# Attention score path reworked: per-head 32-row matmuls on a packed query tile, regrouped softmax tiles, and the V gather moved to another queue

A Trainium2 kernel in Tile, reviewed for correctness before it was run.

## The reference

~~~python
import jax, jax.numpy as jnp
from jax import lax
import numpy as np
D_MODEL = 2048
BATCH = 1
SEQ = 256
DEPTH = 2
GRID_W = 64
N_HEADS = 64
HEAD_DIM = D_MODEL // N_HEADS
WIN_H = 8
WIN_W = 16
POOL_WINDOWS = (2, 4, 8, 16)
N_GROUPS = len(POOL_WINDOWS)
GROUP_CH = D_MODEL // N_GROUPS
D_FF = ((8 * D_MODEL + 3 * 256 - 1) // (3 * 256)) * 256
PLE_DIM = 256
N_MIXERS = 2
N_ATTN = (DEPTH + 1) // 2
N_POOL = DEPTH // 2
RMS_EPS = 1e-6
kernel_name = "hybrid_natten_poolformer_encoder"
def rms_norm(x, g):
    xf = x.astype(jnp.float32)
    y = xf * lax.rsqrt(jnp.mean(xf * xf, axis=-1, keepdims=True) + RMS_EPS)
    return (y * g.astype(jnp.float32)).astype(x.dtype)
def neighbourhood_attention(h, w_qkv, b_qkv, w_o, rpb):
    B, S, _ = h.shape
    rows = S // GRID_W
    kh = min(WIN_H, rows)
    qkv = (h @ w_qkv + b_qkv).reshape(B, S, 3, N_HEADS, HEAD_DIM)
    q = qkv[:, :, 0] * (HEAD_DIM ** -0.5)
    k = qkv[:, :, 1]
    v = qkv[:, :, 2]
    qc = jnp.arange(GRID_W)[:, None]
    kc = jnp.arange(GRID_W)[None, :]
    c_start = jnp.clip(qc - WIN_W // 2, 0, GRID_W - WIN_W)
    col_mask = (kc >= c_start) & (kc < c_start + WIN_W)
    dc_idx = jnp.clip(kc - qc, -(WIN_W - 1), WIN_W - 1) + (WIN_W - 1)
    mask = jnp.broadcast_to(col_mask[:, None, :], (GRID_W, kh, GRID_W)).reshape(GRID_W, kh * GRID_W)
    neg = jnp.finfo(jnp.float32).min
    def row_block(r):
        r_start = jnp.clip(r - kh // 2, 0, rows - kh)
        qb = lax.dynamic_slice_in_dim(q, r * GRID_W, GRID_W, axis=1)
        kb = lax.dynamic_slice_in_dim(k, r_start * GRID_W, kh * GRID_W, axis=1)
        vb = lax.dynamic_slice_in_dim(v, r_start * GRID_W, kh * GRID_W, axis=1)
        dr_idx = r_start + jnp.arange(kh) - r + (WIN_H - 1)
        bias = rpb[:, dr_idx[None, :, None], dc_idx[:, None, :]]
        bias = bias.reshape(N_HEADS, GRID_W, kh * GRID_W).astype(jnp.float32)
        s = jnp.einsum('bqhd,bkhd->bhqk', qb, kb).astype(jnp.float32) + bias[None]
        s = jnp.where(mask[None, None], s, neg)
        pr = jax.nn.softmax(s, axis=-1).astype(vb.dtype)
        return jnp.einsum('bhqk,bkhd->bqhd', pr, vb)
    o = lax.map(row_block, jnp.arange(rows))
    o = jnp.transpose(o, (1, 0, 2, 3, 4)).reshape(B, S, N_HEADS * HEAD_DIM)
    return o @ w_o
def multiscale_pool(h, w_pool, scale):
    B, S, D = h.shape
    hf = h.astype(jnp.float32)
    csum = jnp.concatenate([jnp.zeros((B, 1, D), jnp.float32), lax.cumsum(hf, axis=1)], axis=1)
    csum = csum.reshape(B, S + 1, N_GROUPS, GROUP_CH)
    t = jnp.arange(S)
    means = []
    for g, w in enumerate(POOL_WINDOWS):
        lo = jnp.clip(t - w // 2, 0, S)
        hi = jnp.clip(t + w - w // 2, 0, S)
        cnt = (hi - lo).astype(jnp.float32)
        cg = csum[:, :, g]
        seg = jnp.take(cg, hi, axis=1) - jnp.take(cg, lo, axis=1)
        means.append(seg / cnt[None, :, None])
    pooled = jnp.stack(means, axis=2)
    mixed = (pooled - hf.reshape(B, S, N_GROUPS, GROUP_CH)).astype(h.dtype)
    out = jnp.einsum('bsgc,gce->bsge', mixed, w_pool).reshape(B, S, D)
    return out * scale
def swiglu(h, w_gate, w_up, w_down):
    return (jax.nn.silu(h @ w_gate) * (h @ w_up)) @ w_down
def setup_inputs(seed: int = 0) -> dict:
    key = jax.random.key(seed)
    ks = jax.random.split(key, 24)
    f32 = jnp.float32
    nrm = lambda k, shape, s: jax.random.normal(k, shape, f32) * s
    gain = lambda k, shape: 1.0 + 0.01 * jax.random.normal(k, shape, f32)
    return {
        "x": nrm(ks[0], (BATCH, SEQ, D_MODEL), 1.0),
        "p": nrm(ks[1], (DEPTH, BATCH, SEQ, PLE_DIM), 1.0),
        "attn_norm_g": gain(ks[2], (N_ATTN, D_MODEL)),
        "w_qkv": nrm(ks[3], (N_ATTN, D_MODEL, 3 * D_MODEL), D_MODEL ** -0.5),
        "b_qkv": nrm(ks[4], (N_ATTN, 3 * D_MODEL), 0.01),
        "w_o": nrm(ks[5], (N_ATTN, D_MODEL, D_MODEL), D_MODEL ** -0.5),
        "rpb": nrm(ks[6], (N_ATTN, N_HEADS, 2 * WIN_H - 1, 2 * WIN_W - 1), 0.1),
        "pool_norm_g": gain(ks[7], (N_POOL, D_MODEL)),
        "w_pool": nrm(ks[8], (N_POOL, N_GROUPS, GROUP_CH, GROUP_CH), GROUP_CH ** -0.5),
        "pool_scale": 1.0 + 0.1 * jax.random.normal(ks[9], (N_POOL, D_MODEL), f32),
        "ffn_norm_g": gain(ks[10], (DEPTH, D_MODEL)),
        "w_gate": nrm(ks[11], (DEPTH, D_MODEL, D_FF), D_MODEL ** -0.5),
        "w_up": nrm(ks[12], (DEPTH, D_MODEL, D_FF), D_MODEL ** -0.5),
        "w_down": nrm(ks[13], (DEPTH, D_FF, D_MODEL), D_FF ** -0.5),
        "ple_norm_g": gain(ks[14], (DEPTH, D_MODEL)),
        "w_ple_gate": nrm(ks[15], (DEPTH, D_MODEL, D_MODEL), D_MODEL ** -0.5),
        "b_ple_gate": nrm(ks[16], (DEPTH, D_MODEL), 0.01),
        "w_ple_proj": nrm(ks[17], (DEPTH, PLE_DIM, D_MODEL), PLE_DIM ** -0.5),
        "final_norm_g": gain(ks[18], (D_MODEL,)),
    }
def reference(x, p, attn_norm_g, w_qkv, b_qkv, w_o, rpb, pool_norm_g, w_pool, pool_scale,
              ffn_norm_g, w_gate, w_up, w_down, ple_norm_g, w_ple_gate, b_ple_gate,
              w_ple_proj, final_norm_g):
    for i in range(DEPTH):
        j = i // N_MIXERS
        if i % N_MIXERS == 0:
            x = x + neighbourhood_attention(rms_norm(x, attn_norm_g[j]), w_qkv[j], b_qkv[j], w_o[j], rpb[j])
        else:
            x = x + multiscale_pool(rms_norm(x, pool_norm_g[j]), w_pool[j], pool_scale[j])
        x = x + swiglu(rms_norm(x, ffn_norm_g[i]), w_gate[i], w_up[i], w_down[i])
        gate = jax.nn.sigmoid(rms_norm(x, ple_norm_g[i]) @ w_ple_gate[i] + b_ple_gate[i])
        x = x + (p[i] @ w_ple_proj[i]) * gate
    return rms_norm(x, final_norm_g)
_first_inputs = setup_inputs
def setup_inputs(seed=0):
    import zlib
    import numpy as np
    out = dict(_first_inputs(seed))
    spreads = {}
    factors = {'attn_norm_g': 8.0,
     'b_qkv': 5.772,
     'rpb': 2.96,
     'pool_norm_g': 8.0,
     'ffn_norm_g': 6.747,
     'ple_norm_g': 8.0,
     'b_ple_gate': 8.0,
     'final_norm_g': 5.669}
    for name, (base, spread) in spreads.items():
        noise = np.random.default_rng([zlib.crc32(name.encode()), seed]).standard_normal(out[name].shape)
        drawn = base * np.exp(spread * noise) if base else spread * noise
        out[name] = __import__('jax').numpy.asarray(drawn.astype(out[name].dtype))
    for name, factor in factors.items():
        out[name] = (out[name] * factor).astype(out[name].dtype)
    return out
_narrow_inputs = setup_inputs
def setup_inputs(seed=0):
    out = dict(_narrow_inputs(seed))
    wider = {'pool_norm_g': 12.0,
     'ffn_norm_g': 3.3,
     'ple_norm_g': 12.0,
     'w_ple_gate': 3.33,
     'b_ple_gate': 12.0,
     'final_norm_g': 6.38}
    for name, times in wider.items():
        mean = out[name].mean()
        out[name] = (mean + times * (out[name] - mean)).astype(out[name].dtype)
    return out
_drawn_inputs = setup_inputs
def setup_inputs(seed=0):
    import zlib
    import numpy as np
    out = dict(_drawn_inputs(seed))
    spreads = {}
    factors = {'ple_norm_g': 64.0, 'w_ple_gate': 7.333, 'b_ple_gate': 64.0}
    for name, (base, spread) in spreads.items():
        noise = np.random.default_rng([zlib.crc32(name.encode()), seed]).standard_normal(out[name].shape)
        drawn = base * np.exp(spread * noise) if base else spread * noise
        out[name] = __import__('jax').numpy.asarray(drawn.astype(out[name].dtype))
    for name, factor in factors.items():
        out[name] = (out[name] * factor).astype(out[name].dtype)
    return out
~~~

## The kernel before

This version passed the check below.

~~~python
from contextlib import ExitStack
import concourse.bass as bass
import concourse.tile as tile
from concourse import mybir
from concourse._compat import with_exitstack
from concourse.masks import make_identity
F32 = mybir.dt.float32
F32R = mybir.dt.float32r
AF = mybir.ActivationFunctionType
ALU = mybir.AluOpType
AX = mybir.AxisListType
P = 128
D = 2048
NP = D // 256
S = 256
D_FF = 5632
NF = D_FF // 512
HALVES = (6, 5)
HD = 32
GRID_W = 64
PLE = 256
EPS = 1e-6
WINDOWS = (2, 4, 8, 16)
KEY_LO = (0, 8, 24, 32)
RUN = 133
NEG = -1.0e30
LOOK = 2
URGENT = 150
G_ATTN, G_POOL, G_FFN, G_PLE, G_OUT, B_Q, B_K, B_PLE, S_POOL = 0, 16, 32, 64, 96, 112, 128, 144, 176
N_COLS = 192
def reversed_last(v):
    step, n = v.ap[-1]
    return bass.AP(
        tensor=v.tensor, offset=v.offset + step * (n - 1), ap=[list(d) for d in v.ap[:-1]] + [[-step, n]]
    )
class Weights:
    def __init__(self, tc, ctx, raw_bufs, half_bufs):
        self.nc = tc.nc
        self.raw = ctx.enter_context(tc.tile_pool(name="w_raw", bufs=raw_bufs))
        half = ctx.enter_context(tc.tile_pool(name="w_half", bufs=1))
        self.half, self.slots = half, half_bufs
        for what in ("wh", "wl"):
            for n in range(half_bufs):
                half.tile([P, 8], F32, tag=f"skew_{what}{n}", name=f"skew_{what}{n}")
                half.tile([P, 1024], F32R, tag=f"{what}{n}", name=f"first_{what}{n}")
        self.list, self.at, self.made, self.loaded, self.cut = [], 0, [], [], 0
    def add(self, key, src, cuts=1):
        self.list.append((key, src, cuts))
    def load(self, pieces=None):
        i = len(self.loaded) - (self.cut > 0)
        key, src, cuts = self.list[i]
        nk, n = src.shape[1], src.shape[2]
        if self.cut == 0:
            self.loaded.append(self.raw.tile([P, 2048], F32, tag="raw", name=f"raw_{i}"))
        rv = self.loaded[i][:, : nk * n].rearrange("p (k n) -> p k n", n=n)
        c = nk // cuts
        for u in range(self.cut, cuts if pieces is None else self.cut + pieces):
            self.nc.sync.dma_start(rv[:, u * c : (u + 1) * c], src[:, u * c : (u + 1) * c])
            self.cut = (u + 1) % cuts
    def make(self):
        i = len(self.made)
        key, src, cuts = self.list[i]
        nk, n = src.shape[1], src.shape[2]
        if len(self.loaded) == i:
            self.load()
        raw, self.loaded[i] = self.loaded[i], None
        parts = []
        m = nk * n // 2
        pieces = max(1, cuts // 2)
        for h in range(2):
            slot = (2 * i + h) % self.slots
            wh = self.half.tile([P, 1024], F32R, tag=f"wh{slot}", name=f"wh_{i}_{h}")[:, :m]
            wl = self.half.tile([P, 1024], F32R, tag=f"wl{slot}", name=f"wl_{i}_{h}")[:, :m]
            for u in range(pieces):
                z = slice(u * m // pieces, (u + 1) * m // pieces)
                r = raw[:, h * m + z.start : h * m + z.stop]
                self.nc.scalar.copy(wh[:, z], r)
                self.nc.vector.tensor_tensor(wl[:, z], r, wh[:, z].bitcast(F32), ALU.subtract)
            parts.append((wh.rearrange("p (k n) -> p k n", n=n), wl.rearrange("p (k n) -> p k n", n=n)))
        self.made.append((key, parts))
    def get(self, key):
        while len(self.made) < min(self.at + 1 + LOOK, len(self.list)):
            self.make()
        k, parts = self.made[self.at]
        assert k == key, (k, key)
        self.made[self.at] = None
        self.at += 1
        return parts
class Side:
    def __init__(self):
        self.q = []
    def add(self, f, after=0):
        self.q.append([after, f])
    def step(self):
        if self.q:
            if self.q[0][0] > 0:
                self.q[0][0] -= 1
            else:
                self.q.pop(0)[1]()
    def drain(self):
        while self.q:
            self.q.pop(0)[1]()
@with_exitstack
def tile_encoder(
    ctx: ExitStack,
    tc: tile.TileContext,
    xT, pT, w_qkv, b_qkv, w_o, rpb, w_pool, w_gate, w_up, w_down, w_ple_gate, w_ple_proj,
    vectors, inv_cnt, col_mask, out,
):
    nc = tc.nc
    lead = ctx.enter_context(tc.tile_pool(name="lead", bufs=1))
    ones = lead.tile([P, P], F32, name="ones")
    cols = lead.tile([P, N_COLS], F32, name="cols")
    ident = lead.tile([P, P], F32, name="ident")
    tiny = lead.tile([P, 32], F32, name="tiny")
    half_neg, warm = tiny[:, 0:2], tiny[:, 2:4]
    W = Weights(tc, ctx, 3, 4)
    side = Side()
    const = ctx.enter_context(tc.tile_pool(name="const", bufs=1))
    at_pool = ctx.enter_context(tc.tile_pool(name="at_pool", bufs=8))
    small = ctx.enter_context(tc.tile_pool(name="small", bufs=2))
    work = ctx.enter_context(tc.tile_pool(name="work", bufs=2))
    ps = ctx.enter_context(tc.tile_pool(name="ps", bufs=3, space=bass.MemoryType.PSUM))
    pt = ctx.enter_context(tc.tile_pool(name="pt", bufs=2, space=bass.MemoryType.PSUM))
    def acc(name):
        return ps.tile([P, 2, 512], F32, tag="acc", name=name)
    def tmp_ps(name):
        return pt.tile([P, 512], F32, tag="tp", name=name)
    def urgent():
        return tc.high_priority(URGENT)
    def block(w, k0, nk, c0, n):
        return w[k0 : k0 + nk * P, c0 : c0 + n].rearrange("(k p) n -> p k n", p=P)
    def ff_chunks(h):
        return range(0, HALVES[0]) if h == 0 else range(HALVES[0], NF)
    def list_weights():
        for g in range(4):
            for kind in range(3):
                for kc in range(4):
                    W.add(
                        ("qkv", g, kind, kc), block(w_qkv[0], kc * 512, 4, kind * D + g * 512, 512),
                        4 if (g, kind, kc) in ((0, 0, 0), (0, 0, 1)) else 1,
                    )
            if g > 0:
                for c in range(4):
                    W.add(("wo", g - 1, c), block(w_o[0], (g - 1) * 512, 4, c * 512, 512))
        for c in range(4):
            W.add(("wo", 3, c), block(w_o[0], 3 * 512, 4, c * 512, 512))
        for i in range(2):
            if i == 1:
                for g in range(4):
                    W.add(("pool", g), block(w_pool[0, g], 0, 4, 0, 512))
                for hh in range(2):
                    W.add(("proj", 1, hh), block(w_ple_proj[1], 0, 2, hh * 1024, 1024))
            for h in range(2):
                for j in ff_chunks(h):
                    for m in range(2):
                        for kc in range(4):
                            W.add(("ff", i, j, m, kc), block((w_gate, w_up)[m][i], kc * 512, 4, j * 512, 512))
                for c in range(4):
                    for j in ff_chunks(h):
                        W.add(("down", i, j, c), block(w_down[i], j * 512, 4, c * 512, 512))
            if i == 0:
                for hh in range(2):
                    W.add(("proj", 0, hh), block(w_ple_proj[0], 0, 2, hh * 1024, 1024))
            for c in range(3 if i == 1 else 4):
                for kc in range(4):
                    W.add(("ple", i, c, kc), block(w_ple_gate[i], kc * 512, 4, c * 512, 512))
            if i == 1:
                for f in range(12, 16):
                    W.add(("plast", f), block(w_ple_gate[1], 0, 16, f * P, P))
    list_weights()
    nc.gpsimd.memset(ones, 1.0)
    nc.scalar.activation(warm, ones[:, 0:2], AF.Exp)
    nc.scalar.dma_start(cols, vectors)
    xp = [const.tile([P, 2, S], F32, name=f"x_{q}") for q in range(NP)]
    xv = xT.rearrange("(k p) s -> p k s", p=P)
    for q in range(NP):
        nc.sync.dma_start(xp[q], xv[:, 2 * q : 2 * q + 2, :])
        if q < 4:
            W.load(2)
        elif q == 5:
            W.load()
    make_identity(nc, ident)
    nc.gpsimd.memset(half_neg, -0.5)
    bq_s = cols[:, B_Q : B_Q + 16]
    nc.gpsimd.tensor_scalar_mul(bq_s, bq_s, float(HD) ** -0.5)
    for g, w in enumerate(WINDOWS):
        sg = cols[:, S_POOL + 4 * g : S_POOL + 4 * g + 4]
        nc.gpsimd.tensor_scalar_mul(sg, sg, 1.0 / w)
    taken = [4]
    def pair_of_columns():
        taken[0] += 2
        return tiny[:, taken[0] - 2 : taken[0]]
    class Norm:
        def __init__(self, name, gcol, late=0):
            self.whole = NP - late
            self.name, self.gcol = name, gcol
            self.at = [None] * NP
            self.ss = small.tile([P, 2, S], F32, tag="ss", name=f"ss_{name}")
            self.n = 0
            self.late = []
            self.rows = self.bcast = None
        def g(self, k):
            return cols[:, self.gcol + k : self.gcol + k + 1]
        def split(self, q):
            x = xp[q]
            a = at_pool.tile([P, 2, 2, S], F32R, tag="at", name=f"at_{self.name}_{q}")
            for f in range(2):
                nc.scalar.activation(a[:, f, 0, :], x[:, f, :], AF.Copy, scale=self.g(2 * q + f))
                nc.vector.scalar_tensor_tensor(
                    a[:, f, 1, :], x[:, f, :], self.g(2 * q + f), a[:, f, 0, :].bitcast(F32), ALU.mult, ALU.subtract
                )
            self.at[q] = a
        def fold(self):
            nc.gpsimd.tensor_tensor(self.ss[:, 0, :], self.ss[:, 0, :], self.ss[:, 1, :], ALU.add)
        def square(self, q, eng=None, late=False):
            if self.n == 0:
                sq = self.ss
            else:
                sq = work.tile([P, 2, S], F32, tag="sq", name=f"sq_{self.name}_{q}")
            if eng is None:
                nc.scalar.activation(sq, xp[q], AF.Square)
            else:
                eng.tensor_tensor(sq, xp[q], xp[q], ALU.mult)
            if late:
                self.late += [sq[:, 0, :], sq[:, 1, :]]
            elif self.n > 0:
                nc.gpsimd.tensor_tensor(self.ss, self.ss, sq, ALU.add)
            self.n += 1
            if self.n == self.whole and not late:
                self.fold()
        def pair(self, q, late=False):
            self.split(q)
            self.square(q, late=late)
        def square_late(self, q, f):
            sq = work.tile([P, S], F32, tag="sq", name=f"sq_{self.name}_{q}_{f}")
            nc.vector.tensor_tensor(sq, xp[q][:, f, :], xp[q][:, f, :], ALU.mult)
            self.late.append(sq)
        def rms(self):
            sums = [tmp_ps(f"sum_{self.name}_{t}") for t in range(2)]
            parts = [self.ss[:, 0, :]] + self.late
            for n, s in enumerate(parts):
                for t in range(2):
                    nc.tensor.matmul(
                        sums[t][:, 0:2], lhsT=s[:, t * P : (t + 1) * P], rhs=ones[:, 0:2],
                        start=(n == 0), stop=(n == len(parts) - 1),
                    )
            ms = pair_of_columns()
            for t in range(2):
                nc.vector.tensor_scalar(ms[:, t : t + 1], sums[t][:, 0:1], 1.0 / D, EPS, ALU.mult, ALU.add)
            self.rows = pair_of_columns()
            nc.gpsimd.tensor_tensor(self.rows, ms, half_neg, ALU.pow)
        def spread(self, copy=True):
            b = tmp_ps(f"bps_{self.name}")
            for t in range(2):
                row = self.rows[:, t : t + 1].broadcast_to([P, P])
                nc.tensor.matmul(b[:, t * P : (t + 1) * P], lhsT=row, rhs=ident, start=True, stop=True)
            self.bps = b[:, :S]
            if not copy:
                return
            self.bcast = small.tile([P, S], F32, tag="rstd_b", name=f"rstd_b_{self.name}")
            nc.scalar.copy(self.bcast, b[:, :S])
        def queue(self, a=2, b=2):
            side.add(self.rms, a)
            side.add(self.spread, b)
        def over(self, n):
            return self.bcast.unsqueeze(1).broadcast_to([P, n, S])
    def product(accs, acts, parts, first, last, nk=4):
        per = nk // 2
        for i, a in enumerate(accs):
            for k in range(nk):
                wh, wl = parts[k // per]
                v = acts(k)
                for f in range(2):
                    c = slice((2 * i + f) * P, (2 * i + f + 1) * P)
                    nc.tensor.matmul(
                        a[:, f, :], lhsT=wh[:, k % per, c], rhs=v.rearrange("p a s -> p (a s)"),
                        start=(first and k == 0), stop=False,
                    )
                    nc.tensor.matmul(
                        a[:, f, :S], lhsT=wl[:, k % per, c], rhs=v[:, 0, :], start=False,
                        stop=(last and k == nk - 1),
                    )
            side.step()
    def product_once(outs, acts, parts, first, last, nk=4):
        per = nk // 2
        for f, o in enumerate(outs):
            c = slice(f * P, (f + 1) * P)
            for k in range(nk):
                wh, wl = parts[k // per]
                v = acts(k)
                for n, (w, h) in enumerate(((wh, 0), (wh, 1), (wl, 0))):
                    nc.tensor.matmul(
                        o, lhsT=w[:, k % per, c], rhs=v[:, h, :], start=(first and k == 0 and n == 0),
                        stop=(last and k == nk - 1 and n == 2),
                    )
            if f % 2 == 1:
                side.step()
    def first_halves(accs):
        return [a[:, f, :S] for a in accs for f in range(2)]
    def joined(a, pool, name, tag="join"):
        lo = work.tile([P, 2, S], F32, tag="lo", name=f"lo_{name}")
        nc.scalar.copy(lo, a[:, :, S:])
        s = pool.tile([P, 2, S], F32, tag=tag, name=f"join_{name}")
        nc.vector.tensor_tensor(s, a[:, :, :S], lo, ALU.add)
        return s
    def add_to_x(q, a, once=False):
        nc.vector.tensor_tensor(xp[q], xp[q], a[:, :, :S], ALU.add)
        if once:
            return
        nc.vector.tensor_tensor(xp[q], xp[q], a[:, :, S:], ALU.add)
    def of(tiles, base=0):
        return lambda k: tiles[base + k // 2][:, k % 2]
    def attention(nxt):
        es = ExitStack()
        apo = es.enter_context(tc.tile_pool(name="attn_o", bufs=2))
        ap3 = es.enter_context(tc.tile_pool(name="attn3", bufs=8))
        ap2 = es.enter_context(tc.tile_pool(name="attn2", bufs=2))
        ap_ = es.enter_context(tc.tile_pool(name="attn", bufs=1))
        aps = es.enter_context(tc.tile_pool(name="attn_s", bufs=2))
        mask = aps.tile([P, 2, 32], F32, bufs=1, name="mask")
        nc.gpsimd.dma_start(mask, col_mask)
        norm = Norm("attn", G_ATTN)
        norm.split(0)
        W.make()
        for q in (1, 2, 3):
            norm.split(q)
        W.make()
        for q in (4, 5, 6, 7):
            norm.split(q)
        for q in (0, 2, 4, 6):
            side.add(lambda q=q: (norm.square(q), norm.square(q + 1)))
        side.add(norm.rms, 3)
        side.add(norm.spread)
        qz = []
        for f in range(4):
            z = ap_.tile([P, 4, S], F32, name=f"qz_{f}")
            nc.gpsimd.memset(z, 0.0)
            qz.append(z)
        kT = [None] * 4
        rb_tiles, vw_tiles, oT = {}, {}, {}
        def load_bias(g):
            rb = ap_.tile([P, 16, RUN], F32, tag="rb", name=f"rb_{g}")
            for blk in range(2):
                for r in range(4):
                    start = (7 - r) * 31 - 8 - 8 * blk
                    src = bass.AP(
                        tensor=rpb.tensor, offset=rpb.offset + g * 16 * 465 + start,
                        ap=[[1, 16], [465, 16], [1, RUN]],
                    )
                    p0 = blk * 64 + r * 16
                    nc.gpsimd.dma_start(rb[p0 : p0 + 16], src)
            rb_tiles[g] = rb
        def qk(g, kind):
            accs = [acc(f"qk_{g}_{kind}_{i}") for i in range(2)]
            for kc in range(4):
                product(accs, of(norm.at, 2 * kc), W.get(("qkv", g, kind, kc)), kc == 0, kc == 3)
                if kind == 1 and kc == 0:
                    load_bias(g)
            if norm.bcast is None:
                side.drain()
            for i in range(2):
                sm = joined(accs[i], ap_, f"qk_{g}_{kind}_{i}", "qk_sum")
                nc.vector.tensor_tensor(sm, sm, norm.over(2), ALU.mult)
                for f2 in range(2):
                    f = 2 * i + f2
                    b = g * 4 + f
                    if kind == 0:
                        for j in range(4):
                            pr = slice(j * HD, (j + 1) * HD)
                            nc.scalar.activation(
                                qz[f][pr, j, :].rearrange("p (b r c) -> p r b c", b=4, r=4),
                                reversed_last(sm[pr, f2, :].rearrange("p (r b c) -> p r b c", r=4, b=4)), AF.Identity,
                                bias=bq_s[pr, b : b + 1], scale=float(HD) ** -0.5,
                            )
                    else:
                        kt_ = ap_.tile([P, S], F32, tag=f"kT{f}", name=f"kT_{g}_{f}")
                        nc.scalar.activation(kt_, sm[:, f2, :], AF.Identity, bias=cols[:, B_K + b : B_K + b + 1])
                        kT[f] = kt_
        def v_proj(g):
            vb = ap_.tile([P, 512], F32, tag="vb", name=f"vb_{g}")
            nc.gpsimd.dma_start(vb, b_qkv[0, 2 * D + g * 512 : 2 * D + (g + 1) * 512].partition_broadcast(P))
            a = acc(f"v_{g}")
            for kc in range(4):
                parts = W.get(("qkv", g, 2, kc))
                for k in range(4):
                    wh, wl = parts[k // 2]
                    act = norm.at[2 * kc + k // 2][:, k % 2]
                    first, last = kc == 0 and k == 0, kc == 3 and k == 3
                    for t in range(2):
                        hi, lo = act[:, 0, t * P : (t + 1) * P], act[:, 1, t * P : (t + 1) * P]
                        nc.tensor.matmul(a[:, t, :], lhsT=hi, rhs=wh[:, k % 2, :], start=first, stop=False)
                        nc.tensor.matmul(a[:, t, :], lhsT=hi, rhs=wl[:, k % 2, :], start=False, stop=False)
                        nc.tensor.matmul(a[:, t, :], lhsT=lo, rhs=wh[:, k % 2, :], start=False, stop=last)
                    if k % 2 == 1:
                        side.step()
            v = ap_.tile([P, 2, 512], F32, tag="v", name=f"v_{g}")
            for t in range(2):
                nc.vector.scalar_tensor_tensor(v[:, t, :], a[:, t, :], norm.rows[:, t : t + 1], vb, ALU.mult, ALU.add)
            vw = ap_.tile([P, 4, 512], F32, tag="vw", name=f"vw_{g}")
            for b in range(4):
                for r in range(4):
                    s0 = (r % 2) * 64 + KEY_LO[b]
                    nc.sync.dma_start(vw[r * 32 : (r + 1) * 32, b, :], v[s0 : s0 + 32, r // 2, :])
            vw_tiles[g] = vw
        probs = {}
        def scores(g, f, pr):
            rb = rb_tiles[g]
            bm = ap2.tile([P, 4, 4, 32], F32, tag="bm", name=f"bm_{g}_{f}_{pr}")
            off = 8 if pr == 0 else 0
            base = rb[:, f * 4 : f * 4 + 4, off : off + 1]
            for j in range(4):
                w1 = bass.AP(tensor=base.tensor, offset=base.offset + j * RUN, ap=[list(base.ap[0]), [31, 4], [1, 32]])
                nc.gpsimd.tensor_tensor(bm[:, j], w1, mask[:, pr : pr + 1, :].broadcast_to([P, 4, 32]), ALU.add)
            sp = tmp_ps(f"s_{g}_{f}_{pr}")
            for j in range(4):
                for blk in range(2):
                    b = 2 * pr + blk
                    kv = kT[f].rearrange("p (r c) -> p r c", r=4)[:, :, KEY_LO[b] : KEY_LO[b] + 32]
                    nc.tensor.matmul(
                        sp[blk * 64 : blk * 64 + 64, j * P : (j + 1) * P], lhsT=qz[f][:, j, b * 64 : (b + 1) * 64],
                        rhs=kv, start=True, stop=True,
                    )
            s = ap3.tile([P, 4, P], F32, tag="prob", name=f"p_{g}_{f}_{pr}")
            nc.vector.tensor_tensor(
                s, sp.rearrange("p (j k) -> p j k", j=4), bm.rearrange("p j a b -> p j (a b)"), ALU.add
            )
            mx = aps.tile([P, 4], F32, tag="mx", name=f"mx_{g}_{f}_{pr}")
            nc.vector.tensor_reduce(mx, s, AX.X, ALU.max, negate=True)
            sm = aps.tile([P, 4], F32, tag="sm", name=f"sm_{g}_{f}_{pr}")
            for j in range(4):
                nc.scalar.activation(
                    s[:, j, :], s[:, j, :], AF.Exp, bias=mx[:, j : j + 1], accum_out=sm[:, j : j + 1]
                )
            rc = aps.tile([P, 4], F32, tag="rc", name=f"rc_{g}_{f}_{pr}")
            nc.vector.reciprocal(rc, sm)
            nc.gpsimd.tensor_tensor(s, s, rc.unsqueeze(2).broadcast_to([P, 4, P]), ALU.mult)
            probs[f, pr] = s
        prob_ts = {}
        def prob_t(g, f, pr):
            s = probs.pop((f, pr))
            tp = tmp_ps(f"ptp_{g}_{f}_{pr}")
            for j in range(4):
                nc.tensor.transpose(tp[:, j * P : (j + 1) * P], s[:, j, :], ident)
            o = ap2.tile([P, 4, P], F32, tag="ptT", bufs=3, name=f"pT_{g}_{f}_{pr}")
            nc.scalar.copy(o, tp.rearrange("p (j k) -> p j k", j=4))
            prob_ts[f, pr] = o
        def attend(g, f):
            op = tmp_ps(f"o_{g}_{f}")
            for pr in range(2):
                pv = prob_ts.pop((f, pr))
                for blk in range(2):
                    b = 2 * pr + blk
                    for j in range(4):
                        h = f * 4 + j
                        nc.tensor.matmul(
                            op[j * HD : (j + 1) * HD, b * 64 : (b + 1) * 64],
                            lhsT=vw_tiles[g][:, b, h * HD : (h + 1) * HD], rhs=pv[:, j, blk * 64 : blk * 64 + 64],
                            start=True, stop=True,
                        )
            o = oT[g][f // 2]
            src = reversed_last(op[:, :S].rearrange("p (b r c) -> p r b c", b=4, r=4))
            hi = o[:, f % 2, 0, :].rearrange("p (r b c) -> p r b c", r=4, b=4)
            lo = o[:, f % 2, 1, :].rearrange("p (r b c) -> p r b c", r=4, b=4)
            nc.scalar.copy(hi, src)
            nc.vector.tensor_tensor(lo, src, hi.bitcast(F32), ALU.subtract)
        def queue_scores(g):
            for f in range(4):
                side.add(lambda f=f: (scores(g, f, 0), scores(g, f, 1)), 1)
        def queue_attend(g):
            oT[g] = [apo.tile([P, 2, 2, S], F32R, tag=f"oT{i}", name=f"oT_{g}_{i}") for i in range(2)]
            def task(f):
                if f < 4:
                    prob_t(g, f, 0)
                if f > 0:
                    attend(g, f - 1)
                if f < 4:
                    prob_t(g, f, 1)
            for f in range(5):
                side.add(lambda f=f: task(f), 2 if f == 0 else 0)
        def out_proj(g):
            for c in range(4):
                accs = [acc(f"wo_{g}_{c}_{i}") for i in range(2)]
                if g == 3:
                    product_once(first_halves(accs), of(oT[g]), W.get(("wo", g, c)), True, True)
                else:
                    product(accs, of(oT[g]), W.get(("wo", g, c)), True, True)
                with urgent():
                    for i in range(2):
                        add_to_x(2 * c + i, accs[i], g == 3)
                        if g == 3:
                            nxt.pair(2 * c + i)
        for g in range(4):
            qk(g, 0)
            qk(g, 1)
            side.drain()
            queue_scores(g)
            v_proj(g)
            side.drain()
            queue_attend(g)
            if g > 0:
                out_proj(g - 1)
        side.drain()
        out_proj(3)
        es.close()
    def gate(i, j, norm):
        accs = [acc(f"ff_{i}_{j}_0_{q}") for q in range(2)]
        for kc in range(4):
            product(accs, of(norm.at, 2 * kc), W.get(("ff", i, j, 0, kc)), kc == 0, kc == 3)
        return accs
    def ffn(i, norm, nxt, begun=None):
        es = ExitStack()
        ht_pool = es.enter_context(tc.tile_pool(name=f"ht_{i}", bufs=2 * HALVES[0]))
        fw = es.enter_context(tc.tile_pool(name=f"fw_{i}", bufs=2))
        ht = {}
        def hidden(j):
            gates = []
            for m in range(2):
                if m == 0:
                    accs = begun if j == 0 and begun is not None else gate(i, j, norm)
                else:
                    accs = [acc(f"ff_{i}_{j}_{m}_{q}") for q in range(2)]
                    for kc in range(4):
                        product(accs, of(norm.at, 2 * kc), W.get(("ff", i, j, m, kc)), kc == 0, kc == 3)
                if norm.bcast is None:
                    side.drain()
                for q in range(2):
                    s = joined(accs[q], fw, f"ff_{i}_{j}_{m}_{q}", f"ff{m}{q}")
                    nc.vector.tensor_tensor(s, s, norm.over(2), ALU.mult)
                    if m == 0:
                        nc.scalar.activation(s, s, AF.Silu)
                        gates.append(s)
                        continue
                    nc.vector.tensor_tensor(s, s, gates[q], ALU.mult)
                    h = ht_pool.tile([P, 2, 2, S], F32R, tag="ht", name=f"ht_{i}_{j}_{q}")
                    nc.scalar.copy(h[:, :, 0, :], s)
                    nc.vector.tensor_tensor(h[:, :, 1, :], s, h[:, :, 0, :].bitcast(F32), ALU.subtract)
                    ht[2 * j + q] = h
        for h in range(2):
            js = list(ff_chunks(h))
            for j in js:
                hidden(j)
            for c in range(4):
                accs = [acc(f"dn_{i}_{h}_{c}_{q}") for q in range(2)]
                for j in js:
                    product(accs, of(ht, 2 * j), W.get(("down", i, j, c)), j == js[0], j == js[-1])
                with urgent():
                    for q in range(2):
                        add_to_x(2 * c + q, accs[q])
                        if h == 1:
                            nxt.pair(2 * c + q)
        es.close()
    def project_p(i, between=None):
        raw = pp_pool.tile([P, 2, S], F32, tag="p_raw", name=f"p_{i}")
        nc.gpsimd.dma_start(raw, pT[i].rearrange("(k p) s -> p k s", p=P))
        a = pp_pool.tile([P, 2, 2, S], F32R, tag="p_split", name=f"p_split_{i}")
        nc.scalar.copy(a[:, :, 0, :], raw)
        nc.vector.tensor_tensor(a[:, :, 1, :], raw, a[:, :, 0, :].bitcast(F32), ALU.subtract)
        pp = []
        for hh in range(2):
            if hh == 1 and between is not None:
                between()
            parts = W.get(("proj", i, hh))
            for c in range(2):
                sub = [tuple(w[:, :, c * 512 : (c + 1) * 512] for w in h) for h in parts]
                accs = [acc(f"pp_{i}_{hh}_{c}_{q}") for q in range(2)]
                product_once(first_halves(accs), lambda k: a[:, k], sub, True, True, nk=2)
                with urgent():
                  for q in range(2):
                    t = pp_pool.tile([P, 2, S], F32, tag=f"pp{len(pp)}", name=f"pp_{i}_{len(pp)}")
                    nc.scalar.copy(t, accs[q][:, :, :S])
                    pp.append(t)
        return pp
    def ple(i, norm, pp, nxt):
        es = ExitStack()
        pw = es.enter_context(tc.tile_pool(name=f"pw_{i}", bufs=2))
        def sigmoid(z, k):
            b = B_PLE + i * 16 + k
            nc.scalar.activation(z, z, AF.Sigmoid, bias=cols[:, b : b + 1])
        for c in range(3 if i == 1 else 4):
            accs = [acc(f"pl_{i}_{c}_{q}") for q in range(2)]
            for kc in range(4):
                product(accs, of(norm.at, 2 * kc), W.get(("ple", i, c, kc)), kc == 0, kc == 3)
            if norm.bcast is None:
                side.drain()
            with urgent():
              for u in range(2):
                q = 2 * c + u
                z = joined(accs[u], pw, f"pl_{i}_{q}", f"z{u}")
                nc.vector.tensor_tensor(z, z, norm.over(2), ALU.mult)
                for f in range(2):
                    sigmoid(z[:, f, :], 2 * q + f)
                nc.vector.tensor_tensor(z, z, pp[q], ALU.mult)
                nc.vector.tensor_tensor(xp[q], xp[q], z, ALU.add)
                if i == 0:
                    nxt.pair(q, late=(q >= nxt.whole))
                else:
                    nxt.square(q)
                    scale_out(q)
        if i == 1:
            for k in range(12, 16):
                q, f = k // 2, k % 2
                a = acc(f"pl_{i}_ft_{k}")[:, 0, :S]
                product_once([a], of(norm.at), W.get(("plast", k)), True, True, nk=16)
                z = pw.tile([P, S], F32, tag="z_ft", name=f"z_ft_{k}")
                nc.vector.tensor_tensor(z, a, norm.bcast, ALU.mult)
                sigmoid(z, k)
                nc.vector.tensor_tensor(z, z, pp[q][:, f, :], ALU.mult)
                nc.vector.tensor_tensor(xp[q][:, f, :], xp[q][:, f, :], z, ALU.add)
                if k == 13:
                    nxt.square(q)
                    scale_out(q)
                if q == 7:
                    nxt.square_late(q, f)
        es.close()
    def scale_out(q):
        for f in range(2):
            k = G_OUT + 2 * q + f
            nc.gpsimd.tensor_scalar_mul(xp[q][:, f, :], xp[q][:, f, :], cols[:, k : k + 1])
    def prepare_pool(mp):
        counts = mp.tile([P, 4, S], F32, name="counts")
        nc.gpsimd.dma_start(counts, inv_cnt.partition_broadcast(P))
        bands = []
        for g, w in enumerate(WINDOWS):
            half = w // 2
            n = mp.tile([P, 1, S], F32, tag="n", bufs=2, name=f"n_{g}")
            nc.gpsimd.memset(n, float(w))
            for t0, t1 in ((0, 8), (S - 8, S)):
                nc.vector.reciprocal(n[:, 0, t0:t1], counts[:, g, t0:t1])
            one = mp.tile([P, 2, S], F32, tag="one", bufs=2, name=f"one_{g}")
            diag = mp.tile([P, 2, S], F32, tag="diag", bufs=2, name=f"diag_{g}")
            nc.gpsimd.memset(one, 1.0)
            for t in range(2):
                nc.gpsimd.affine_select(
                    out=one[:, t, :], in_=one[:, t, :], compare_op=ALU.is_ge, fill=0.0, base=t * P + half,
                    pattern=[[-1, S]], channel_multiplier=1,
                )
                nc.gpsimd.affine_select(
                    out=one[:, t, :], in_=one[:, t, :], compare_op=ALU.is_ge, fill=0.0, base=half - 1 - t * P,
                    pattern=[[1, S]], channel_multiplier=-1,
                )
                nc.gpsimd.affine_select(
                    out=diag[:, t, :], in_=n[:, 0, :], compare_op=ALU.is_equal, fill=0.0, base=t * P,
                    pattern=[[-1, S]], channel_multiplier=1,
                )
            nc.gpsimd.tensor_tensor(one, one, diag, ALU.subtract)
            band = mp.tile([P, 2, S], F32R, name=f"band_{g}")
            nc.scalar.copy(band, one)
            bands.append(band)
        return counts, bands
    def pool_mixer(norm, nxt, counts, bands):
        es = ExitStack()
        mp = es.enter_context(tc.tile_pool(name="mixed", bufs=2))
        def project(g):
            a = acc(f"pm_{g}")
            parts = W.get(("pool", g))
            for k in range(4):
                wh, wl = parts[k // 2]
                act = norm.at[2 * g + k // 2][:, k % 2]
                for t in range(2):
                    hi, lo = act[:, 0, t * P : (t + 1) * P], act[:, 1, t * P : (t + 1) * P]
                    nc.tensor.matmul(a[:, t, :], lhsT=hi, rhs=wh[:, k % 2, :], start=(k == 0), stop=False)
                    nc.tensor.matmul(a[:, t, :], lhsT=hi, rhs=wl[:, k % 2, :], start=False, stop=False)
                    nc.tensor.matmul(a[:, t, :], lhsT=lo, rhs=wh[:, k % 2, :], start=False, stop=(k == 3))
                if k % 2 == 1:
                    side.step()
            return a
        def halves(g, a):
            zh = mp.tile([P, 2, 512], F32R, tag="zh", name=f"zh_{g}")
            zl = mp.tile([P, 2, 512], F32R, tag="zl", name=f"zl_{g}")
            with urgent():
                for t in range(2):
                    row = norm.rows[:, t : t + 1]
                    nc.scalar.activation(zh[:, t, :], a[:, t, :], AF.Copy, scale=row)
                    nc.vector.scalar_tensor_tensor(
                        zl[:, t, :], a[:, t, :], row, zh[:, t, :].bitcast(F32), ALU.mult, ALU.subtract
                    )
            return zh, zl
        def mix(g, z):
            w = WINDOWS[g]
            half = w // 2
            a = acc(f"mix_{g}")
            for c in range(4):
                o = a[:, c // 2, (c % 2) * S : (c % 2 + 1) * S]
                for n, (t, h) in enumerate(((0, 0), (0, 1), (1, 0), (1, 1))):
                    nc.tensor.matmul(
                        o, lhsT=z[h][:, t, c * P : (c + 1) * P], rhs=bands[g][:, t, :], start=(n == 0), stop=(n == 3)
                    )
            side.step()
            with urgent():
                v = a.rearrange("p b (f s) -> p (b f) s", f=2)
                for t0, t1 in ((0, half), (S - half + 1, S)):
                    if t1 > t0:
                        inv = counts[:, g : g + 1, t0:t1].broadcast_to([P, 4, t1 - t0])
                        nc.vector.scalar_tensor_tensor(
                            v[:, :, t0:t1], v[:, :, t0:t1], float(w), inv, ALU.mult, ALU.mult
                        )
                for u in range(2):
                    q = 2 * g + u
                    for f in range(2):
                        k = S_POOL + 2 * q + f
                        nc.vector.scalar_tensor_tensor(
                            xp[q][:, f, :], v[:, 2 * u + f, :], cols[:, k : k + 1], xp[q][:, f, :], ALU.mult, ALU.add
                        )
                    nxt.pair(q)
        first = [project(g) for g in range(3)]
        side.drain()
        z = halves(0, first[0])
        z1 = halves(1, first[1])
        mix(0, z)
        z = halves(2, first[2])
        mix(1, z1)
        z1 = halves(3, project(3))
        mix(2, z)
        pp = project_p(1, lambda: mix(3, z1))
        begun = gate(1, 0, nxt)
        es.close()
        return pp, begun
    n_f0 = Norm("f0", G_FFN)
    attention(n_f0)
    pp_pool = ctx.enter_context(tc.tile_pool(name="pp", bufs=1))
    n_f0.queue()
    n_p0 = Norm("p0", G_PLE)
    ffn(0, n_f0, n_p0)
    pp0 = project_p(0)
    n_p0.queue(1, 1)
    n_m = Norm("m", G_POOL, late=1)
    n_f1 = Norm("f1", G_FFN + 16)
    with tc.tile_pool(name="mix", bufs=1) as mp:
        ready = prepare_pool(mp)
        ple(0, n_p0, pp0, n_m)
        side.add(n_m.rms, 3)
        pp1, begun = pool_mixer(n_m, n_f1, *ready)
    n_f1.queue(1, 1)
    n_p1 = Norm("p1", G_PLE + 16)
    ffn(1, n_f1, n_p1, begun)
    n_p1.queue()
    n_o = Norm("o", G_OUT, late=1)
    ple(1, n_p1, pp1, n_o)
    n_o.rms()
    n_o.spread(copy=False)
    ov = out.rearrange("(k p) s -> p k s", p=P)
    for q in range(NP):
        for f in range(2) if q in (0, 7) else (slice(0, 2),):
            x = xp[q][:, f, :]
            if q == 7:
                nc.vector.scalar_tensor_tensor(x, x, n_o.g(2 * q + f), n_o.bps, ALU.mult, ALU.mult)
            elif q == 0:
                nc.vector.tensor_tensor(x, x, n_o.bps, ALU.mult)
            else:
                nc.vector.tensor_tensor(x, x, n_o.bps.unsqueeze(1).broadcast_to([P, 2, S]), ALU.mult)
            if q == 0:
                (nc.sync if f == 0 else nc.scalar).dma_start(ov[:, f, :], x)
        if q > 0:
            (nc.sync if q % 2 == 1 else nc.scalar).dma_start(ov[:, 2 * q : 2 * q + 2, :], xp[q])
_WEIGHTS = ["w_qkv", "b_qkv", "w_o", "rpb", "w_pool", "w_gate", "w_up", "w_down", "w_ple_gate", "w_ple_proj"]
def _layout(inputs):
    import numpy as np
    given = {
        "xT": np.ascontiguousarray(np.asarray(inputs["x"])[0].T),
        "pT": np.ascontiguousarray(np.asarray(inputs["p"])[:, 0].transpose(0, 2, 1)),
    }
    for name in _WEIGHTS:
        given[name] = np.ascontiguousarray(inputs[name])
    vec = [inputs[n] for n in ("attn_norm_g", "pool_norm_g", "ffn_norm_g", "ple_norm_g", "final_norm_g")]
    vec += [np.asarray(inputs["b_qkv"])[0, : 2 * D], inputs["b_ple_gate"], inputs["pool_scale"]]
    flat = np.concatenate([np.asarray(v).reshape(-1, P) for v in vec])
    given["vectors"] = np.ascontiguousarray(flat.T)
    return given
def _shape_constants():
    import numpy as np
    t = np.arange(S)
    inv = np.zeros((4, S), np.float32)
    for g, w in enumerate(WINDOWS):
        lo, hi = np.clip(t - w // 2, 0, S), np.clip(t + w - w // 2, 0, S)
        inv[g] = np.float32(1.0) / (hi - lo).astype(np.float32)
    mask = np.zeros((2, 4, 16, 2, 32), np.float32)
    for blk in range(2):
        for pr in range(2):
            b = 2 * pr + blk
            c = 16 * b + 15 - np.arange(16)
            c0 = np.clip(c - 8, 0, GRID_W - 16)
            kc = KEY_LO[b] + np.arange(32)
            ok = (kc[None] >= c0[:, None]) & (kc[None] < c0[:, None] + 16)
            mask[blk, :, :, pr, :] = np.where(ok, np.float32(0.0), np.float32(NEG))[None]
    return {"inv_cnt": inv, "col_mask": mask.reshape(P, 2, 32)}
def kernel(**inputs):
    import numpy as _np
    import concourse.bacc as _bacc
    import concourse.tile as _tile
    from concourse import mybir as _mybir
    from concourse.bass_utils import run_bass_kernel_spmd as _run
    nc = _bacc.Bacc("TRN2", target_bir_lowering=False, num_devices=1)
    arrays, args = {}, []
    given = _layout(inputs)
    given.update(_shape_constants())
    for name, a in given.items():
        arrays[f"in_{name}_dram"] = a
        args.append(nc.dram_tensor(f"in_{name}_dram", a.shape, _mybir.dt.from_np(a.dtype), kind="ExternalInput").ap())
    args.append(nc.dram_tensor("out_0_dram", (D, S), _mybir.dt.float32, kind="ExternalOutput").ap())
    with _tile.TileContext(nc) as tc:
        tile_encoder(tc, *args)
    r = _run(nc, [arrays], core_ids=[0])
    return _np.ascontiguousarray(r.results[0]["out_0_dram"].T)[None]
~~~

## The change

The zero-padded query tiles are replaced by one packed `qT` tile per four heads. Each head's scores are then computed as a 32-row matmul on its own row group of the PE array. The four heads of a block write four different PSUM banks, so neighbouring matmuls can overlap. Softmax tiles now hold two heads by two column-block pairs, `attend` indexes them accordingly, and the PSUM evacuations are given higher priority. The V gather DMAs move to the scalar queue, away from the weight stream.

~~~diff
--- before.py
+++ after.py
@@ -331,14 +331,9 @@
         for q in (0, 2, 4, 6):
             side.add(lambda q=q: (norm.square(q), norm.square(q + 1)))
         side.add(norm.rms, 3)
         side.add(norm.spread)
-        qz = []
-        for f in range(4):
-            z = ap_.tile([P, 4, S], F32, name=f"qz_{f}")
-            nc.gpsimd.memset(z, 0.0)
-            qz.append(z)
-        kT = [None] * 4
+        qT, kT = [None] * 4, [None] * 4
         rb_tiles, vw_tiles, oT = {}, {}, {}
         def load_bias(g):
             rb = ap_.tile([P, 16, RUN], F32, tag="rb", name=f"rb_{g}")
             for blk in range(2):
@@ -365,15 +360,15 @@
                 for f2 in range(2):
                     f = 2 * i + f2
                     b = g * 4 + f
                     if kind == 0:
-                        for j in range(4):
-                            pr = slice(j * HD, (j + 1) * HD)
-                            nc.scalar.activation(
-                                qz[f][pr, j, :].rearrange("p (b r c) -> p r b c", b=4, r=4),
-                                reversed_last(sm[pr, f2, :].rearrange("p (r b c) -> p r b c", r=4, b=4)), AF.Identity,
-                                bias=bq_s[pr, b : b + 1], scale=float(HD) ** -0.5,
-                            )
+                        qt_ = ap_.tile([P, S], F32, tag=f"qT{f}", name=f"qT_{g}_{f}")
+                        nc.scalar.activation(
+                            qt_.rearrange("p (b r c) -> p r b c", b=4, r=4),
+                            reversed_last(sm[:, f2, :].rearrange("p (r b c) -> p r b c", r=4, b=4)), AF.Identity,
+                            bias=bq_s[:, b : b + 1], scale=float(HD) ** -0.5,
+                        )
+                        qT[f] = qt_
                     else:
                         kt_ = ap_.tile([P, S], F32, tag=f"kT{f}", name=f"kT_{g}_{f}")
                         nc.scalar.activation(kt_, sm[:, f2, :], AF.Identity, bias=cols[:, B_K + b : B_K + b + 1])
                         kT[f] = kt_
@@ -394,80 +389,90 @@
                         nc.tensor.matmul(a[:, t, :], lhsT=lo, rhs=wh[:, k % 2, :], start=False, stop=last)
                     if k % 2 == 1:
                         side.step()
             v = ap_.tile([P, 2, 512], F32, tag="v", name=f"v_{g}")
-            for t in range(2):
+            with urgent():
+              for t in range(2):
                 nc.vector.scalar_tensor_tensor(v[:, t, :], a[:, t, :], norm.rows[:, t : t + 1], vb, ALU.mult, ALU.add)
             vw = ap_.tile([P, 4, 512], F32, tag="vw", name=f"vw_{g}")
             for b in range(4):
                 for r in range(4):
                     s0 = (r % 2) * 64 + KEY_LO[b]
-                    nc.sync.dma_start(vw[r * 32 : (r + 1) * 32, b, :], v[s0 : s0 + 32, r // 2, :])
+                    nc.scalar.dma_start(vw[r * 32 : (r + 1) * 32, b, :], v[s0 : s0 + 32, r // 2, :])
             vw_tiles[g] = vw
         probs = {}
-        def scores(g, f, pr):
+        def scores(g, f):
             rb = rb_tiles[g]
-            bm = ap2.tile([P, 4, 4, 32], F32, tag="bm", name=f"bm_{g}_{f}_{pr}")
-            off = 8 if pr == 0 else 0
-            base = rb[:, f * 4 : f * 4 + 4, off : off + 1]
-            for j in range(4):
-                w1 = bass.AP(tensor=base.tensor, offset=base.offset + j * RUN, ap=[list(base.ap[0]), [31, 4], [1, 32]])
-                nc.gpsimd.tensor_tensor(bm[:, j], w1, mask[:, pr : pr + 1, :].broadcast_to([P, 4, 32]), ALU.add)
-            sp = tmp_ps(f"s_{g}_{f}_{pr}")
-            for j in range(4):
+            sp = [acc(f"s_{g}_{f}_{h}") for h in range(2)]
+            for pr in range(2):
                 for blk in range(2):
                     b = 2 * pr + blk
-                    kv = kT[f].rearrange("p (r c) -> p r c", r=4)[:, :, KEY_LO[b] : KEY_LO[b] + 32]
-                    nc.tensor.matmul(
-                        sp[blk * 64 : blk * 64 + 64, j * P : (j + 1) * P], lhsT=qz[f][:, j, b * 64 : (b + 1) * 64],
-                        rhs=kv, start=True, stop=True,
-                    )
-            s = ap3.tile([P, 4, P], F32, tag="prob", name=f"p_{g}_{f}_{pr}")
-            nc.vector.tensor_tensor(
-                s, sp.rearrange("p (j k) -> p j k", j=4), bm.rearrange("p j a b -> p j (a b)"), ALU.add
-            )
-            mx = aps.tile([P, 4], F32, tag="mx", name=f"mx_{g}_{f}_{pr}")
+                    for j in range(4):
+                        rows = slice(j * HD, (j + 1) * HD)
+                        kv = kT[f][rows].rearrange("p (r c) -> p r c", r=4)[:, :, KEY_LO[b] : KEY_LO[b] + 32]
+                        nc.tensor.matmul(
+                            sp[j // 2][blk * 64 : blk * 64 + 64, j % 2, pr * P : (pr + 1) * P],
+                            lhsT=qT[f][rows, b * 64 : (b + 1) * 64], rhs=kv, start=True, stop=True,
+                        )
+            for h in range(2):
+                softmax(g, f, h, sp[h], rb)
+        def softmax(g, f, h, sp, rb):
+            bm = ap2.tile([P, 2, 2, 4, 32], F32, tag="bm", name=f"bm_{g}_{f}_{h}")
+            for j in range(2):
+                for p2 in range(2):
+                    n, off = f * 4 + h * 2 + j, 8 if p2 == 0 else 0
+                    base = rb[:, n : n + 1, off : off + 1]
+                    w1 = bass.AP(tensor=base.tensor, offset=base.offset, ap=[list(base.ap[0]), [31, 4], [1, 32]])
+                    nc.gpsimd.tensor_tensor(
+                        bm[:, j, p2], w1, mask[:, p2 : p2 + 1, :].broadcast_to([P, 4, 32]), ALU.add
+                    )
+            s = ap3.tile([P, 4, P], F32, tag="prob", name=f"p_{g}_{f}_{h}")
+            with urgent():
+                nc.vector.tensor_tensor(
+                    s.rearrange("p (j b) k -> p j (b k)", j=2), sp[:, :, :S],
+                    bm.rearrange("p j b r c -> p j (b r c)"), ALU.add,
+                )
+            mx = aps.tile([P, 4], F32, tag="mx", name=f"mx_{g}_{f}_{h}")
             nc.vector.tensor_reduce(mx, s, AX.X, ALU.max, negate=True)
-            sm = aps.tile([P, 4], F32, tag="sm", name=f"sm_{g}_{f}_{pr}")
+            sm = aps.tile([P, 4], F32, tag="sm", name=f"sm_{g}_{f}_{h}")
             for j in range(4):
                 nc.scalar.activation(
                     s[:, j, :], s[:, j, :], AF.Exp, bias=mx[:, j : j + 1], accum_out=sm[:, j : j + 1]
                 )
-            rc = aps.tile([P, 4], F32, tag="rc", name=f"rc_{g}_{f}_{pr}")
+            rc = aps.tile([P, 4], F32, tag="rc", name=f"rc_{g}_{f}_{h}")
             nc.vector.reciprocal(rc, sm)
             nc.gpsimd.tensor_tensor(s, s, rc.unsqueeze(2).broadcast_to([P, 4, P]), ALU.mult)
-            probs[f, pr] = s
+            probs[f, h] = s
         prob_ts = {}
-        def prob_t(g, f, pr):
-            s = probs.pop((f, pr))
-            tp = tmp_ps(f"ptp_{g}_{f}_{pr}")
+        def prob_t(g, f, h):
+            s = probs.pop((f, h))
+            tp = tmp_ps(f"ptp_{g}_{f}_{h}")
             for j in range(4):
                 nc.tensor.transpose(tp[:, j * P : (j + 1) * P], s[:, j, :], ident)
-            o = ap2.tile([P, 4, P], F32, tag="ptT", bufs=3, name=f"pT_{g}_{f}_{pr}")
+            o = ap2.tile([P, 4, P], F32, tag="ptT", bufs=3, name=f"pT_{g}_{f}_{h}")
             nc.scalar.copy(o, tp.rearrange("p (j k) -> p j k", j=4))
-            prob_ts[f, pr] = o
+            prob_ts[f, h] = o
         def attend(g, f):
             op = tmp_ps(f"o_{g}_{f}")
-            for pr in range(2):
-                pv = prob_ts.pop((f, pr))
-                for blk in range(2):
-                    b = 2 * pr + blk
-                    for j in range(4):
-                        h = f * 4 + j
-                        nc.tensor.matmul(
-                            op[j * HD : (j + 1) * HD, b * 64 : (b + 1) * 64],
-                            lhsT=vw_tiles[g][:, b, h * HD : (h + 1) * HD], rhs=pv[:, j, blk * 64 : blk * 64 + 64],
-                            start=True, stop=True,
-                        )
+            pv = [prob_ts.pop((f, h)) for h in range(2)]
+            for b in range(4):
+                pr, blk = b // 2, b % 2
+                for j in range(4):
+                    h = f * 4 + j
+                    nc.tensor.matmul(
+                        op[j * HD : (j + 1) * HD, b * 64 : (b + 1) * 64],
+                        lhsT=vw_tiles[g][:, b, h * HD : (h + 1) * HD],
+                        rhs=pv[j // 2][:, 2 * (j % 2) + pr, blk * 64 : blk * 64 + 64], start=True, stop=True,
+                    )
             o = oT[g][f // 2]
             src = reversed_last(op[:, :S].rearrange("p (b r c) -> p r b c", b=4, r=4))
             hi = o[:, f % 2, 0, :].rearrange("p (r b c) -> p r b c", r=4, b=4)
             lo = o[:, f % 2, 1, :].rearrange("p (r b c) -> p r b c", r=4, b=4)
             nc.scalar.copy(hi, src)
             nc.vector.tensor_tensor(lo, src, hi.bitcast(F32), ALU.subtract)
         def queue_scores(g):
             for f in range(4):
-                side.add(lambda f=f: (scores(g, f, 0), scores(g, f, 1)), 1)
+                side.add(lambda f=f: scores(g, f), 0 if f == 0 else 1)
         def queue_attend(g):
             oT[g] = [apo.tile([P, 2, 2, S], F32R, tag=f"oT{i}", name=f"oT_{g}_{i}") for i in range(2)]
             def task(f):
                 if f < 4:
@@ -476,9 +481,9 @@
                     attend(g, f - 1)
                 if f < 4:
                     prob_t(g, f, 1)
             for f in range(5):
-                side.add(lambda f=f: task(f), 2 if f == 0 else 0)
+                side.add(lambda f=f: task(f), 3 if f == 0 else 0)
         def out_proj(g):
             for c in range(4):
                 accs = [acc(f"wo_{g}_{c}_{i}") for i in range(2)]
                 if g == 3:
~~~

## The check

The check is the build for the chip, then a run in the instruction-level simulator with its race detector on. The run must end, and the outputs must be finite and agree with the reference within bounds. The ways it can end:

A. it passes
B. a data race: two accesses to the same memory (SBUF, PSUM or DRAM) that nothing orders, a PSUM bank conflict among them
C. a semaphore race: a wait that different increments can meet, or an increment or clear that is not ordered with a wait and can change what the wait sees
D. deadlock or hang: instructions wait on each other for ever, whether the build finds the cycle, the simulator stops, or the run times out
E. NaN or inf turns up in an output or on the way
F. wrong values: finite, but they differ from the reference by more than the check allows
G. a read of memory that was never written or still holds another tile's data, or an access out of bounds
H. the build refuses the kernel: no space, an operand or instruction that the hardware rules do not allow, or a check of the builder such as low-precision accumulation
I. the chip stops the program with an error

## The review, before the run

**Row tiles and PSUM banks (highest risk).** Scores now contract over 32 partitions: `lhsT=qT[f][rows, ...]` and `rhs=kv`, both starting at partition 32j. The Trainium skill's PSUM page says writes from different row tiles into one bank and quadrant collide.

- The destination is `sp[j // 2][blk * 64 : ..., j % 2, pr * P : ...]`. An `acc` tile is `[P, 2, 512]` F32, which is two banks.
- Heads j = 0..3 therefore land in sp[0] bank 0, sp[0] bank 1, sp[1] bank 0 and sp[1] bank 1. One bank only ever sees one row tile.
- A later `f` reuses those banks only after the DVE add has read them, and Tile orders that reuse.

**PSUM coverage.** Each bank receives partitions 0-63 and 64-127 (`blk`) and columns 0-127 and 128-255 (`pr`). The add reads `sp[:, :, :S]`, which is exactly that area. Every matmul is `start=True, stop=True`, so clearing written bits loses no partial sum.

**Slots of `acc` (3 slots, 6 banks; `pt` has the other 2).**
- `v_proj` writes `v_g` first, at k = 0, and holds it to the end.
- Eight `side.step()` calls fall inside `v_proj`. The score tasks run at steps 1, 3, 5 and 7, each taking two `acc` tiles, so the peak is exactly 3.
- `f+1` needs the slots of `f`. Their release depends on the DVE add, which needs `bm`, hence `rb` and `mask`, plus a `prob` slot. None of these depends on `v_g` finishing.
- `v_g` outlives later tiles of its tag. A strict rotation would block on it, but slots come from a free pool.

**Other slots.**
- `prob`: 8 tiles per group for 8 bufs. `side.drain()` before `queue_scores(g)` has emitted every transpose of group g-1.
- `ptT`: at most (f-1,0), (f-1,1) and (f,0) are live, for 3 bufs.
- `qT{f}`, `kT{f}`, `rb` and `vw` have one buf each, and their readers are all emitted before the next group's first write.
- Delaying attend by 3 steps still fits. `out_proj` gives 8 steps, and the five tasks run at steps 4 to 8.

**Layout.**
- Row `j*32` of `qT[f]` is head 4f+j, as `qz[f][pr, j]` was. The free order `(b r c)` and the column reversal are unchanged.
- `s.rearrange("p (j b) k -> p j (b k)", j=2)` puts head j%2, pair pr at index 2*(j%2)+pr. `attend` reads `pv[j // 2][:, 2 * (j % 2) + pr, blk * 64 : ...]`, which matches.
- `tensor_reduce` and Exp still work on one 128-key row per index.

**Bias.** `n = f*4 + h*2 + j` selects the head, and `off` is 8 for pair 0 as before. The largest index is 8 + 93 + 31 = 132, below `RUN` = 133. The mask uses `p2`, and `bm[:, j, p2]` has the same order as `s`.

**V path.** The sixteen `nc.scalar.dma_start` calls read `v` after its DVE write and fill all of `vw`. Only the issuing queue changed, and Tile supplies the waits. `with urgent()` changes priority, not dependencies.

**Uninitialised data.** Dropping the `qz` memset is safe because no zero padding is read any more. The single activation writes all 128 partitions and all 256 columns of `qt_`.

**Numerics.** The old padding contributed exact zeros, so the fp32 scores are the same products. SBUF use falls by about 12 KiB per partition.

**Build rules.** The place that deserves the least trust is the fp32 matmul at row group 96 with a 64-wide column tile. The skill's TensorE page lists row positions 0/32/64/96 and shows row and column tiling composing. The earlier kernel already placed fp32 matmul outputs at partition 96 in `attend`, and `lhsT` and `rhs` share a start partition here.

Chances: A 87%, B 2%, C 1%, D 3%, E 1%, F 2%, G 1%, H 3%, I 0%.

Forecast: A

## The result

The version passed the check. It also gave the right result on a Trainium2 chip.

## Why

The version passed the check and gave the right result on a Trainium2 chip. No run with a part left out is shown, so every broken variant named below is not run.

**Row tiles against banks.** The old kernel put four heads into one bank, `sp[..., j * P : (j + 1) * P]`. It could do so because `qz` was zero-padded and every matmul used all 128 rows. The new matmuls use `rows = slice(j * HD, (j + 1) * HD)`, so heads j = 0..3 are four different row tiles.

The destination `sp[j // 2][blk * 64 : blk * 64 + 64, j % 2, pr * P : (pr + 1) * P]` sends them to two `[P, 2, 512]` tiles of two banks each. That makes four banks, each written by one row tile within a block. Keeping the old one-bank destination with the new 32-row operands would let different row tiles write one bank and quadrant at once, the collision the review describes.

**Three `acc` slots.** `v_g` takes one slot at its first matmul and keeps it until the DVE write of `v` has read it. The score tasks carry delays of 0, 1, 1, 1, so they run at steps 1, 3, 5 and 7 of the eight in `v_proj`. Each takes two slots, which makes three in all.

In code order, the scores of block f come first, then the adds in `softmax` that read them, then the scores of block f+1. For its `acc` slots, block f+1 therefore waits on reads placed before it. Those adds need `bm` and a `prob` slot, not the end of `v_g`.

In code order, moving the add into a later side task than the next block's scores would ask for more than three live tiles. Strict rotation would also have handed the second block the slot that `v_g` still holds. The build found no deadlock.

**What is read was written.** The four (blk, pr) pairs of a head fill both partition halves and columns 0 to 255 of its bank. The add reads `sp[:, :, :S]`, exactly that area. Reading all 512 columns would touch columns that no score matmul wrote.

**Index agreement.** The softmax tile has index `2*(j%2)+pr` through `s.rearrange("p (j b) k -> p j (b k)", j=2)`. `attend` reads `pv[j // 2][:, 2 * (j % 2) + pr, blk * 64 : blk * 64 + 64]`. Swapping the two factors would pair one head's weights with another head's values and stay finite. The bias follows the same order, `bm[:, j, p2]`, and its last index 8 + 93 + 31 = 132 stays inside `RUN = 133`.

**Dropped zeros.** The memset can go because `qt_` is written on all 128 partitions and 256 columns by one activation, and `lhsT=qT[f][rows, ...]` reads only the head's own rows. Keeping 128-row operands on both sides with the packed tile would have summed four heads into each score.

**V gather.** `nc.scalar.dma_start` puts the wait for `v` on the scalar engine's sequencer. In code order, the scalar copies that make the V weights come first, then the V matmuls, then the DVE write of `v`, then these DMAs. The DMAs wait on earlier work, and none of that work waits on them.

**Not settled.** The runs do not show which matmuls actually overlapped, how close the slots came to blocking, or whether the new order is faster.

## On a chip

A simulator pass alone would leave open whether writes from different row tiles really stay apart in PSUM. The Trainium skill's PSUM page says that two of them meeting in one bank and quadrant raise an error, or give silently wrong sums when the outputs are very narrow. Here the chip also gave the right result, which settles the values for that run and says nothing of other inputs or of the overlap reached.

## The review in hindsight

The forecast was right. The deciding step was the bank count: "One bank only ever sees one row tile." Within a block it follows from `sp[j // 2]` and `j % 2`. Across blocks a bank can meet another row tile, and there the review's next line, on reuse after the DVE add, is needed as well. Together they answer the row-tile collision that the 32-row operands bring in. The slot count, with tasks at steps 1, 3, 5 and 7 and a peak of exactly 3, answered the deadlock question for the `acc` slots, together with the review's point that each release depends on the DVE add and not on `v_g`.

One step was thin. On the V path the review wrote "Only the issuing queue changed, and Tile supplies the waits." Moving a DMA to `nc.scalar` also puts its wait into the stream that makes the weight copies. The code order of copies, V matmuls, the write of `v` and then the DMAs shows that no cycle arises, but the review did not walk through it.

The doubt about fp32 matmuls at row group 96 was fair to name. The build and the chip run both accepted it.

## What to carry to other kernels

When zero-padded full-height matmuls become short row-tile matmuls, recheck the PSUM destinations: each bank and quadrant should see one row tile until its reader has finished. When temporaries move into a pool where a long accumulation already holds a slot, count the live tiles step by step and confirm that each release comes before the next request in code order. When a softmax tile is regrouped, write out its index formula at the producer, the bias and the consumer, and compare the three.
